# A change to a kernel

A Trainium2 kernel in Tile for eight cores. Each change is traced through the code before it is run; then its result is given, and at the end why.

## The inputs

From the reference program:

~~~python
D_MODEL = 1024
BATCH = 1
SEQ = 256
DEPTH = 1
ATT_HEADS = 8
HEAD_DIM = 64
ATT_WIDTH = ATT_HEADS * HEAD_DIM
MOBA_BLOCK = 256
MOBA_TOPK = 3
Q_CHUNK = 64
ATT_SCALE = 1.0 / math.sqrt(HEAD_DIM)
SSM_WIDTH = D_MODEL // 2
SSM_GROUP = 16
SSM_GROUPS = SSM_WIDTH // SSM_GROUP
SSM_STATE = 64
DT_MIN = 1e-3
DT_MAX = 1e-1
D_FF = 2816
N_ADA = 9
EPS = 1e-6
NEG = -1e30
IN_SPLITS = [ATT_WIDTH, 2 * ATT_WIDTH, 3 * ATT_WIDTH, 3 * ATT_WIDTH + SSM_WIDTH,
             3 * ATT_WIDTH + SSM_WIDTH + D_MODEL]
IN_COLS = 3 * ATT_WIDTH + SSM_WIDTH + 2 * D_MODEL
kernel_name = "hybrid_moba_s5_macaron_adaln"
_first_inputs = setup_float32
_narrow_inputs = setup_float32
~~~

The reference program's inputs, by name, type and shape, before any split over the cores:

~~~text
x: bfloat16 [1, 256, 1024]
c: bfloat16 [1, 1024]
w_ada: bfloat16 [1, 1024, 9216]
b_ada: bfloat16 [1, 9216]
norm_ffn1: bfloat16 [1, 1024]
w_ffn1_in: bfloat16 [1, 1024, 5632]
w_ffn1_out: bfloat16 [1, 2816, 1024]
norm_mix: bfloat16 [1, 1024]
w_in: bfloat16 [1, 1024, 4096]
lam_re: bfloat16 [1, 32, 64]
lam_im: bfloat16 [1, 32, 64]
log_dt: bfloat16 [1, 32]
ssm_b_re: bfloat16 [1, 32, 64, 16]
ssm_b_im: bfloat16 [1, 32, 64, 16]
ssm_c_re: bfloat16 [1, 32, 16, 64]
ssm_c_im: bfloat16 [1, 32, 16, 64]
ssm_d: bfloat16 [1, 512]
w_glu: bfloat16 [1, 512, 512]
b_glu: bfloat16 [1, 512]
w_br_att: bfloat16 [1, 512, 1024]
w_br_ssm: bfloat16 [1, 512, 1024]
w_out: bfloat16 [1, 1024, 1024]
norm_ffn2: bfloat16 [1, 1024]
w_ffn2_in: bfloat16 [1, 1024, 5632]
w_ffn2_out: bfloat16 [1, 2816, 1024]
norm_final: bfloat16 [1024]
~~~

## The kernel

This version passes the check below. Parts that the changes do not touch are left out, as marked.

~~~python
import contextlib
import math
import numpy as np
import concourse.bass as bass
from concourse import mybir
F32 = mybir.dt.float32
BF = mybir.dt.bfloat16
A = mybir.AluOpType
ACTF = mybir.ActivationFunctionType
X = mybir.AxisListType.X
ENG = mybir.EngineType
D = 1024
NH = 352
KD = 8
L = 4
EPS = 1e-6
NKV = 8 + 65
ALL8 = ("core_a", "core_b", "hbm")
SHARED = {"fg", "fth", "fth1", "fa1", "fu", "cm", "send", "gth", "q"}
KORD = (0, 4, 1, 5, 2, 6, 3, 7)
HID = ((0, 128), (128, 128), (256, 96))
def input_shard_spec():
# ... lines 23 to 37 left out
def _bf16(a):
    import ml_dtypes
    return np.asarray(a).astype(ml_dtypes.bfloat16)
def _own_table():
    t = np.zeros((8, 128, 9), dtype=np.float32)
    for r in range(8):
        t[r, :, r] = 1.0
        t[r, :, 8] = 2.0 ** (-(r + 1))
    return t
def _rel_table():
    p = np.arange(128)[:, None]
    k0 = np.arange(128)[None, :]
    k1 = np.arange(256)[None, :]
    ra = np.where(k0 <= p, k0 - p, -1e33)
    rb = np.where(k1 <= p + 128, k1 - (p + 128), -1e33)
    return _bf16(np.concatenate([ra, rb], axis=1).astype(np.float32))
def kernel(tc, ins, outs):
    nc = tc.nc
    PE, V, S, P, SP = nc.tensor, nc.vector, nc.scalar, nc.gpsimd, nc.sync
    out = outs[0]
    RG = [list(range(8))]
# ... lines 59 to 63 left out
    with contextlib.ExitStack() as es:
        W = es.enter_context(tc.sbuf_pool(name="w", bufs=1))
        T = es.enter_context(tc.sbuf_pool(name="tmp", bufs=3))
# ... lines 67 to 71 left out
        def sb(shape, dt=F32, name=None):
            cnt[0] += 1
            if name in SHARED:
                return T.tile(shape, dt, name=f"{name}_{cnt[0]}", tag=name)
            return W.tile(shape, dt, name=f"{name or 't'}_{cnt[0]}", tag=f"{name or 't'}_{cnt[0]}")
        def ps(pool, shape, dt=F32):
            cnt[0] += 1
            tag = {id(psA): "A", id(psB): "B", id(psC): "C", id(psD): "D"}[id(pool)]
            return pool.tile(shape, dt, name=f"ps{tag}_{cnt[0]}", tag=tag)
        def mm(o, l, r, start, stop):
            return PE.matmul(o, l, r, start=start, stop=stop, skip_group_check=True)
        es.enter_context(tc.manual_schedule(engines={ENG.PE, ENG.DVE, ENG.Activation, ENG.Pool, ENG.SP}))
        r0 = sb([128, 8, 2], F32, "r0")
# ... lines 85 to 104 left out
        def xch(dst, src, repeat=None, rearrange=None, sizes=None):
            dst = dst if isinstance(dst, bass.AP) else dst[:]
            sem = cc.sems[semi[0]]
            semi[0] += 1
            kw = dict(repeat=repeat) if repeat else dict(rearrange=rearrange)
            inc = cc.remote_dma_broadcast_einops(dst, src, remote_sem=sem, sizes=sizes, **kw)
            cc.wait_inc(sem, inc, acquire=[dst])
        AG = "R p f -> S p R f"
# ... lines 113 to 116 left out
        def wcols(w, c0, n):
            return w[0].rearrange("(k p) c -> p k c", p=128)[:, :, bass.ds(c0, n)]
        ada_src = ins["w_ada"][0].rearrange("(p k) c -> p k c", p=128)
        wad = [sb([128, 8, n], BF, "wada") for n in (256, 384, 512)]
        def load_ada(i, c0, n, step):
            for k in range(0, 8, step):
                SP.dma_start(out=wad[i][:, k:k + step, :], in_=ada_src[:, k:k + step, bass.ds(spid * n + c0, n)])
        load_ada(0, 0, 256, 4)
        own = sb([128, 9], F32, "own")
        def ffn_in_tile():
            return sb([128, KD, 2, NH], BF, "wfi")
        def load_ffn_in(t, w, ks):
            src = w[0].rearrange("(k p) (u c) -> p k u c", p=128, u=2)
            for kk in ks:
                SP.dma_start(out=t[:, kk, :, :], in_=src[:, kk, :, bass.ds(spid * NH, NH)])
        def load_ffn_out(t, w):
            SP.dma_start(out=t[:, 0, :], in_=w[0, 0:128, :])
            SP.dma_start(out=t[:, 1, :], in_=w[0, 128:256, :])
            SP.dma_start(out=t[0:96, 2, :], in_=w[0, 256:352, :])
        wfi1, wfi2 = ffn_in_tile(), ffn_in_tile()
        wfo1 = sb([128, 3, D], BF, "wfo")
        wfo2 = sb([128, 3, D], BF, "wfo")
# ... lines 139 to 148 left out
        def load_early():
            load_ffn_in(wfi1, ins["w_ffn1_in"], KORD[3:])
            load_ffn_out(wfo1, ins["w_ffn1_out"])
            SP.dma_start(out=own[:], in_=odram[bass.ds(spid, 1), :, :].rearrange("o p c -> p (o c)"))
            load_ada(1, 2048, 384, 2)
            SP.dma_start(out=xo_sb[:], in_=ins["x"][0].rearrange("(h p) d -> p h d", p=128)[:, :, bass.ds(spid * 128, 128)])
        def load_rest():
            for dst, c0 in ((64, 1536 + spid * 64), (128, spid * 64), (192, 512 + spid * 64), (256, 1024 + spid * 64)):
                for k in range(0, 8, 4):
                    SP.dma_start(out=win[:, k:k + 4, dst:dst + 64], in_=wcols(ins["w_in"], c0, 64)[:, k:k + 4])
            for k in range(0, 8, 2):
                SP.dma_start(out=win[:, k:k + 2, 320:448], in_=wcols(ins["w_in"], 2048 + spid * 128, 128)[:, k:k + 2])
            load_win2((0,))
        def load_win2(ks):
            for k in ks:
                SP.dma_start(out=win[:, k:k + 2, 448:576], in_=wcols(ins["w_in"], 3072 + spid * 128, 128)[:, k:k + 2])
        def load_mid():
            load_win2((2, 4, 6))
            SP.dma_start(out=rel[:], in_=rdram[:, :])
            load_glu(0)
        def load_glu(b):
            SP.dma_start(out=wglu[:, b:b + 2, :], in_=ins["w_glu"][0].rearrange("(p b) f -> p b f", b=4)[:, b:b + 2])
        def load_wad2(k, n):
            SP.dma_start(out=wad[2][:, k:k + n, :], in_=ada_src[:, k:k + n, bass.ds(spid * 512 + 5120, 512)])
        def load_l1():
            load_wad2(0, 1)
        def load_l2():
            load_glu(2)
            SP.dma_start(out=bglu[0:1, :], in_=ins["b_glu"][0:1, :])
            for k, n in ((1, 1), (2, 2), (4, 2)):
                load_wad2(k, n)
        def load_g1():
            load_wad2(6, 2)
            for t, w in ((wbra, "w_br_att"), (wbrs, "w_br_ssm")):
                SP.dma_start(out=t[:], in_=ins[w][0].rearrange("(p b) f -> p b f", b=4))
            load_wout((0, 2, 4, 6))
        def load_wout(ks):
            for k in ks:
                SP.dma_start(out=wout[:, k:k + 2], in_=ins["w_out"][0].rearrange("(k p) c -> p k c", p=128)[:, k:k + 2])
        def load_w2(ks):
            load_ffn_in(wfi2, ins["w_ffn2_in"], ks)
        def load_g5():
            SP.dma_start(out=nfb[:], in_=ins["norm_final"].rearrange("(o d) -> o d", o=1)[:, bass.ds(spid * 128, 128)].partition_broadcast(128))
            load_ffn_out(wfo2, ins["w_ffn2_out"])
        idb = sb([128, 128], BF, "idb")
        S.dma_start(out=idb[:], in_=idram[:, :])
# ... lines 195 to 209 left out
        V.memset(ones_b[:], 1.0)
        def warm(n):
            dpt = ps(psD, [128, 512])
            for _ in range(n):
                mm(dpt[:], ones_b[:, 0:128], ones_b[:], True, True)
        warm(11)
        twos = sb([128, 128], BF, "twos")
        V.memset(twos[:], 2.0)
# ... lines 218 to 235 left out
        dum = sb([1, 1], F32, "dum")
        S.activation(xh[:, 0], x_sb[:, 0, :], ACTF.Square, accum_out=ss1[:, 0:1])
        S.activation(cth[:], c_sb[:], ACTF.Tanh, scale=0.5)
        V.scalar_tensor_tensor(ctmp[:], cth[:], 1.0, c_sb[:], A.add, A.mult)
        V.tensor_scalar(csl[:], ctmp[:], 0.5, None, A.mult)
        S.activation(xh[:, 1], x_sb[:, 1, :], ACTF.Square, accum_out=ss1[:, 1:2])
        S.activation(dt[:], prm[:, 4:6], ACTF.Exp)
        idf = sb([128, 128], F32, "idf")
        ms1 = sb([128, 2], F32, "ms1")
# ... lines 245 to 250 left out
        def ada_mm(i, nj):
            p = ps(psC, [128, nj])
            for k0 in (0, 4):
                for j in range(nj):
                    for k in range(k0, k0 + 4):
                        mm(p[:, j:j + 1], wad[i][:, k, j * 128:j * 128 + 128], csl[:, k:k + 1], k == 0 and j == 0, k == 7)
            return p
        def ada_send(p, nj, rbuf):
            e = sb([128, nj], F32, "e")
            V.tensor_copy(e[:], p[:])
            xch(rbuf, e[:], repeat=AG)
        ada_send(ada_mm(0, 2), 2, r0)
        warm(3)
        for h in range(2):
            V.tensor_scalar(xh[:, h, :], x_sb[:, h, :], rs1[:, h:h + 1], None, A.mult)
# ... lines 266 to 285 left out
        def phases():
            MAGIC = 12582912.0
            V.tensor_tensor(la[:], prm[:, 0:2], dt[:], A.mult)
            V.scalar_tensor_tensor(ph[:], prm[:, 2:4], 1.0 / (2 * math.pi), dt[:], A.mult, A.mult)
            for j in range(2):
                S.activation(mag[:, j, :], kv[:, 0:8], ACTF.Exp, scale=la[:, j:j + 1])
            S.activation(dum[:], hpi[0:1, :], ACTF.Silu)
            for j in range(2):
                V.tensor_scalar(tf[:, j, :], kv[:], ph[:, j:j + 1], None, A.mult)
# ... lines 295 to 297 left out
            V.scalar_tensor_tensor(tab[:], tf[:], -1.0, tf[:], A.mult, A.max)
            S.activation(sn[:], tf[:], ACTF.Sin, scale=2 * math.pi * (1 - 1e-7))
            S.activation(cs[:], tab[:], ACTF.Sin, scale=-2 * math.pi * (1 - 1e-7), bias=hpi[:])
        pT = sb([128, 104], F32, "pT")
        pTp = ps(psC, [128, 80], BF)
        tpx = [ps(psB, [128, 4, 256], BF) for _ in range(2)]
        def xtr(h):
            for k in range(8):
                PE.transpose(tpx[k // 4][:, k % 4, h * 128:h * 128 + 128], xh[:, h, k * 128:k * 128 + 128], idb[:])
# ... lines 307 to 309 left out
        V.tensor_copy(pT[:, 0:80], pTp[:])
        warm(1)
        m0 = sb([128, 16], F32, "m0")
        V.tensor_tensor(m0[:], r0[:].rearrange("p r j -> p (r j)"), pT[:, 0:16], A.add)
# ... lines 314 to 316 left out
        for k in KORD:
# ... lines 318 to 320 left out
            else:
                S.activation(hT[k][:], src, ACTF.Identity, scale=gs0[:, k:k + 1], bias=m0[:, k:k + 1])
        phases()
        def rs_sum(recv):
            p = ps(psC, [128, 128])
            for R in range(8):
                mm(p[:], idb[:], recv[:, R, :], R == 0, R == 7)
            return p
        def sn_sqa(xn):
            sq = sb([128, 128], BF, "sq")
            S.activation(sq[:], xn, ACTF.Square)
            return sq
        def sn_sqm(sq):
            sp = ps(psC, [128, 1])
            mm(sp[:], sq[:], ones_b[:, 0:1], True, True)
            return sp
        def sn_spay(sp, rsx):
            spay = sb([128, 1], F32, "spay")
            V.tensor_scalar(spay[:], sp[:], 1.0 / D, EPS / 8, A.mult, A.add)
            xch(rsx, spay[:], repeat=AG)
        def norm_ms(rsx):
            ms = sb([128, 1], F32, "msr")
            V.tensor_reduce(ms[:], rsx[:, :, 0], X, A.add)
            rs = sb([128, 1], F32, "rsr")
            P.tensor_tensor(rs[:], ms[:], half[:, 0:1], A.pow)
            return ms, rs
        def norm_dg(mr, std):
            ms, rs = mr
            stdb = None
            if std:
                stdb = sb([128, 128], BF, "stdb")
                V.tensor_scalar(stdb[:], ones_b[:, 0:128], ms[:], rs[:], A.mult, A.mult)
            dg = sb([128, 128], F32, "dg")
            P.tensor_scalar(dg[:], idf[:], rs[:], 0.0, A.mult, A.add)
            return dg, stdb, rs
        def norm_a(rsx, std):
            return norm_dg(norm_ms(rsx), std)
        def norm_b(dgs, rbc, srow):
            dg, stdb, _ = dgs
            bp = ps(psC, [128, 256])
            if stdb is not None:
                mm(bp[:, 128:256], stdb[:], idb[:], True, True)
            mm(bp[:, 0:128], onef[:], dg[:], True, True)
            if stdb is not None:
                S.copy(srow, bp[:, 128:256])
            S.copy(rbc, bp[:, 0:128])
        TT = sb([128, 2, 2, 2, 65], F32, "TT")
# ... lines 368 to 372 left out
        st = [dict(), dict()]
        x0T = sb([128, 256], F32, "x0T")
        x1 = [sb([128, 128], F32, "x1") for _ in range(2)]
        ada1 = sb([128, 24], F32, "ada1")
        acts = [sb([128, 3, 128], BF, "act") for _ in range(2)]
        gu1 = [None, None]
        gu1[0] = [ps(psA, [128, 2, 128]) for _ in HID]
        def ffn1_in(h, ks):
            for k in ks:
                for i, (o, n) in enumerate(HID):
                    for u in range(2):
                        mm(gu1[h][i][:n, u, :], wfi1[:, k, u, o:o + n], hT[k][:, h * 128:h * 128 + 128],
                           k == 0 and u == 0, k == KD - 1)
        def ffn1_act(h):
            for i, (o, n) in enumerate(HID):
                th = sb([128, 128], BF, "fth1")
                S.activation(th[:n], gu1[h][i][:n, 0], ACTF.Silu)
                V.tensor_tensor(acts[h][:n, i, :], th[:n], gu1[h][i][:n, 1], A.mult)
        th1 = []
        def ffn1_th():
            for i, (o, n) in enumerate(HID):
                th = sb([128, 128], BF, "fth1")
                th1.append(th)
                S.activation(th[:n], gu1[1][i][:n, 0], ACTF.Silu)
        def ffn1_am(i):
            n = HID[i][1]
            V.tensor_tensor(acts[1][:n, i, :], th1[i][:n], gu1[1][i][:n, 1], A.mult)
        def evac(send, yps, act=False):
            S.copy(send[:, 0:3, :], yps[0][:])
            (S.copy if act else V.tensor_copy)(send[:, 3:6, :], yps[1][:])
            S.copy(send[:, 6:8, :], yps[2][:])
        def ffn1_evac(h):
            st[h]["send"] = send = sb([128, 8, 128], BF, "send")
            evac(send, yps1[h], h == 0)
        def ffn1_xch(h):
            xch(rE1[h], st[h]["send"][:], rearrange="R p S f -> S p R f")
        yps1 = [[], []]
        CH = ((0, 3), (3, 3), (6, 2))
        def ffn1_out(h, cs_):
            for ci in cs_:
                m0_, mn = CH[ci]
                yp = ps(psA if h == 0 or ci == 2 else psB, [128, mn, 128])
                yps1[h].append(yp)
                for m4 in range(mn):
                    m = m0_ + m4
                    for i, (o, n) in enumerate(HID):
                        mm(yp[:, m4, :], wfo1[:n, i, m * 128:m * 128 + 128], acts[h][:n, i, :], i == 0, i == 2)
        def ffn1_out_i(is_):
            if not yps1[1]:
                yps1[1].extend(ps(psA, [128, CH[ci][1], 128]) for ci in range(3))
            for i in is_:
                n = HID[i][1]
                for ci, (m0_, mn) in enumerate(CH):
                    for m4 in range(mn):
                        mm(yps1[1][ci][:, m4, :], wfo1[:n, i, (m0_ + m4) * 128:(m0_ + m4 + 1) * 128], acts[1][:n, i, :],
                           i == 0 and m4 == 0, i == 2)
# ... lines 429 to 443 left out
        def rb(h):
            return rbc2[:, h * 128:h * 128 + 128]
# ... lines 446 to 463 left out
        def mx_sqa(h):
            st[h]["sqt"] = sn_sqa(x1[h][:])
        def mx_sqm(h):
            st[h]["ssp"] = sn_sqm(st[h]["sqt"])
        def mx_spay(h):
            sn_spay(st[h]["ssp"], rE2s[h])
        def shift2_row():
            p = ps(psC, [1, 192])
            for k in range(KD):
                mm(p[:], rE2[0][:, k, 128:129], win[:, k, 64:256], k == 0, k == KD - 1)
            S.copy(shr[0:1, 64:256], p[:])
            S.copy(shr[0:1, 0:64], p[:, 0:64])
        def shift2_col():
            st[0]["pc"] = pc = ps(psC, [64, 1])
            for k in range(KD):
                mm(pc[:], win[:, k, 256:320], rE2[0][:, k, 128:129], k == 0, k == KD - 1)
        def shift2_cpy():
            V.tensor_copy(shc[0:64, 0:1], st[0]["pc"][:])
        def gate(h, g, ks):
            for k in ks:
                mm(st[h]["gp"][:, g], win[:, k, 320 + 128 * g:448 + 128 * g], rE2[h][:, k, 0:129 - h], k == 0, k == KD - 1)
        def m_u(h):
            st[h]["up"] = up = ps(psA, [128, 128])
            for k in range(KD):
                mm(up[:], win[:, k, 0:128], rE2[h][:, k, 0:128], k == 0, False)
        def m_qk(h):
            st[h]["qk"] = qk = ps(psA, [128, 128])
            for k in range(KD):
                mm(qk[:], win[:, k, 128:256], rE2[h][:, k, 0:128], k == 0, False)
        def m_v(h):
            st[h]["vp"] = vp = ps(psB, [128, 64])
            for k in range(KD):
                mm(vp[:], rE2[h][:, k, 0:128], win[:, k, 256:320], k == 0, k == KD - 1)
        def m_stats(h):
            st[h]["dgs"] = norm_a(rE2s[h], True)
        def ms_a(h):
            st[h]["mr"] = norm_ms(rE2s[h])
        def ms_b(h):
            st[h]["dgs"] = norm_dg(st[h]["mr"], True)
        def m_bc(h):
            norm_b(st[h]["dgs"], rb(h), srow2[h][:])
        def m_shift(h):
            mm(st[h]["up"][:], shr[:, 0:128], srow2[h][:], False, True)
            mm(st[h]["qk"][:], shr[:, 128:256], srow2[h][:], False, True)
        def m_gate(h, g, ks=range(KD)):
            if "gp" not in st[h]:
                st[h]["gp"] = ps(psD if h else psA, [128, 2, 129 - h])
            gate(h, g, ks)
        def m_u2(h):
            for ip in range(2):
                hp = slice(64 * ip, 64 * ip + 64)
                V.tensor_tensor(
                    u2[h][hp],
                    st[h]["up"][hp].rearrange("p (m q i) -> p i q m", q=2, i=2)[:, ip],
                    rb(h)[hp].rearrange("p (m q i) -> p i q m", q=2, i=2)[:, ip],
                    A.mult,
                )
        def m_kt(h):
            V.tensor_tensor(kT[:, h * 128:h * 128 + 128], st[h]["qk"][64:128], rb(h)[64:128], A.mult)
        def m_vq(h):
            rsq = sb([128, 1], F32, "rsq")
            st[h]["rsq"] = rsq
            S.activation(rsq[:], st[h]["dgs"][2][:], ACTF.Copy, scale=0.125)
            S.activation(vt[:, h, :], st[h]["vp"][:], ACTF.Copy, scale=st[h]["dgs"][2][:])
        def m_q(h):
            S.copy(qT[h][:], st[h]["qk"][0:64])
        def m_wp(h):
            st[h]["wp"] = wp = ps(psB, [128, 4, 32])
            for ri in range(2):
                for j in range(2):
                    for q in range(2):
                        mm(wp[:, ri * 2 + j, :], WinT[q][:, ri, j, :], u2[h][:, q, :], q == 0, q == 1)
        def m_P(h):
            lo = 32 * h
            Pm = sb([128, 2, 4, 32], F32, "Pm")
            st[h]["Pm"] = Pm
            V.tensor_tensor(
                Pm[:], st[h]["wp"][:].unsqueeze(1).broadcast_to([128, 2, 4, 32]),
                TT[:, :, :, :, 1 + lo:33 + lo].rearrange("p a r j m -> p a (r j) m"), A.mult)
        def m_zin(h):
            Pm = st[h]["Pm"]
            V.tensor_tensor(zin[h][:, :, 1:33].rearrange("p (a j) m -> p a j m", a=2), Pm[:, :, 0:2, :], Pm[:, :, 2:4, :], A.add)
        def m_scan(h):
            V.tensor_tensor_scan(
                z[h][:].rearrange("p a m -> p (a m)"), d0[:].rearrange("p r j m -> p (r j m)"),
                zin[h][:].rearrange("p a m -> p (a m)"), 0.0, A.mult, A.add)
        def m_carry():
            V.tensor_copy(zin[1][:, :, 0:1], z[0][:, :, 32:33])
        def m_Q(h):
            lo = 32 * h
            Qm = sb([128, 2, 4, 32], F32, "Qm")
            st[h]["Qm"] = Qm
            V.tensor_tensor(
                Qm[:], z[h][:, :, 0:32].unsqueeze(1).broadcast_to([128, 2, 4, 32]),
                TT[:, :, :, :, lo:32 + lo].rearrange("p a r j m -> p a (r j) m"), A.mult)
        def m_X(h):
            Qm = st[h]["Qm"]
            Xs = sb([128, 2, 2, 32], BF, "Xs")
            V.tensor_tensor(Xs[:], Qm[:, :, 0:2, :], Qm[:, :, 2:4, :], A.add)
            st[h]["Xs"] = Xs
        def m_gr(h):
            for g in range(2):
                m_gr1(h, g)
        def m_gr1(h, g):
            V.tensor_tensor(gr[h][:, g], st[h]["gp"][:, g, 0:128], rb(h), A.mult)
            if h == 0:
                V.tensor_scalar(shc[:, 1 + g:2 + g], st[h]["gp"][:, g, 128:129], 0.5, None, A.mult)
        def m_sp(h):
            nk = 128 * (h + 1)
            st[h]["sp"] = sp = ps(psB, [128, 256])
            mm(sp[:, :nk], qT[h][:], kT[:, :nk], True, True)
        def m_sc(h):
            nk = 128 * (h + 1)
            st[h]["sc"] = sc = sb([128, 256], F32, "sc")
            rl = rel[:, 0:128] if h == 0 else rel[:, 128:384]
            V.scalar_tensor_tensor(sc[:, :nk], st[h]["sp"][:, :nk], st[h]["rsq"][:], rl, A.mult, A.add)
        def m_max(h):
            nk = 128 * (h + 1)
            st[h]["nmx"] = nmx = sb([128, 1], F32, "nmx")
            V.tensor_reduce(nmx[:], st[h]["sc"][:, :nk], X, A.max, negate=True)
        def m_exp(h):
            nk = 128 * (h + 1)
            st[h]["pr"] = pr = sb([128, 256], BF, "pr")
            st[h]["sm"] = sm = sb([128, 1], F32, "sm")
            S.activation(pr[:, :nk], st[h]["sc"][:, :nk], ACTF.Exp, bias=st[h]["nmx"][:], accum_out=sm[:])
        def m_rec(h):
            V.reciprocal(st[h]["sm"][:], st[h]["sm"][:])
        def m_pn(h):
            nk = 128 * (h + 1)
            st[h]["pn"] = pn = sb([128, 256], BF, "pn")
            V.tensor_scalar(pn[:, :nk], st[h]["pr"][:, :nk], st[h]["sm"][:], None, A.mult)
        def m_ypD(h):
            st[h]["yp"] = yp = ps(psC, [128, 2, 32])
            mm(yp[:].rearrange("p q m -> p (q m)"), Dd[:], u2[h][:].rearrange("p q m -> p (q m)"), True, False)
            mm(yp[:].rearrange("p q m -> p (q m)"), Dm[:, 0, :], u2[h][:].rearrange("p q m -> p (q m)"), False, False)
            mm(yp[:, 1, :], Dm[:, 1, :], u2[h][:, 0, :], False, False)
        def m_ypX(h):
            yp, Xs = st[h]["yp"], st[h]["Xs"]
            for qi in range(2):
                for ri in range(2):
                    for j in range(2):
                        mm(yp[:, qi, :], CAblk[:, ri, j, 2 * qi:2 * qi + 2, :].rearrange("p s c -> p (s c)"), Xs[:, ri, j, :],
                           False, ri == 1 and j == 1)
        def m_g1(h):
            ypf = st[h]["yp"][:].rearrange("p q m -> p (q m)")
            st[h]["ypf"] = ypf
            st[h]["g1"] = g1 = sb([128, 64], F32, "g1")
            S.activation(g1[:], ypf, ACTF.Square)
        def m_g2(h):
            st[h]["g2"] = g2 = sb([128, 64], F32, "g2")
            V.tensor_scalar(g2[:], st[h]["g1"][:], 0.044715, 1.0, A.mult, A.add)
        def m_g3(h):
            st[h]["g3"] = g3 = sb([128, 64], F32, "g3")
            V.tensor_tensor(g3[:], st[h]["g2"][:], st[h]["ypf"], A.mult)
        def m_g4(h):
            st[h]["g4"] = g4 = sb([128, 64], F32, "g4")
            S.activation(g4[:], st[h]["g3"][:], ACTF.Tanh, scale=math.sqrt(2 / math.pi))
        def m_yg(h):
            yg = sb([128, 64], BF, "yg")
            V.scalar_tensor_tensor(yg[:], st[h]["g4"][:], 1.0, st[h]["ypf"], A.add, A.mult)
            for i in range(2):
                xch(rS[h][:, 4 * i:4 * i + 4], yg[64 * i:64 * i + 64, :], repeat="R (c b) f -> S (R c) b f", sizes={"b": 4})
        def m_pt(h):
            nk = 128 * (h + 1)
            pn = st[h]["pn"]
            pt = ps(psB if h else psD, [128, 256], BF)
            for kb in range(h + 1):
                PE.transpose(pt[:, kb * 128:kb * 128 + 128], pn[:, kb * 128:kb * 128 + 128], idb[:])
            st[h]["pts"] = pts = sb([128, 256], BF, "pts")
            S.copy(pts[:, :nk], pt[:, :nk])
        def m_yt(h):
            pts = st[h]["pts"]
            yt = ps(psC, [64, 128])
            for kb in range(h + 1):
                mm(yt[:], vt[:, kb, :], pts[:, kb * 128:kb * 128 + 128], kb == 0, kb == h)
            ya = sb([64, 128], BF, "ya")
            S.activation(ya[:], yt[:], ACTF.Identity, bias=shc[0:64, 0:1])
            xch(rA[h], ya[:], repeat="R (c b) f -> S (R c) b f", sizes={"b": 4})
        def m_gth(h, g):
                S.activation(gth[h][:, g], gr[h][:, g], ACTF.Tanh, scale=0.5, bias=shc[:, 1 + g:2 + g])
        def m_tsg(h):
            P.tensor_scalar(tsg[h][:], gth[h][:, 1], 1.0, 1.0, A.mult, A.add)
        def merge_z(h, ms):
            rSv = rS[h][:].rearrange("p (i b) f -> p b i f", i=2)
            if ms[0] == 0:
                st[h]["zt"] = sb([128, 4, 128], BF, "zt")
            zt = st[h]["zt"]
            for m2 in ms:
                zp = ps(psA if m2 == 0 else psB, [128, 2, 128])
                for mi in range(2):
                    mt = 2 * m2 + mi
                    mm(zp[:, mi, :], bglu[:].rearrange("o (p t) -> o t p", t=4)[:, mt], twos[:], True, False)
                    for b in range(4):
                        mm(zp[:, mi, :], wglu[:, b].rearrange("k (p t) -> k t p", t=4)[:, mt], rSv[:, b], False, b == 3)
                S.activation(zt[:, 2 * m2:2 * m2 + 2], zp[:], ACTF.Tanh, scale=0.25)
        def merge_a(h):
            st[h]["ap"] = ap_ = ps(psA, [128, 128])
            for b in range(4):
                mm(ap_[:], wbra[:, b, :], rA[h][:, b, :], b == 0, b == 3)
        def merge_ys(h, bs):
            rSv = rS[h][:].rearrange("p (i b) f -> p b i f", i=2)
            zt = st[h]["zt"]
            if bs[0] == 0:
                st[h]["ys"] = sb([128, 4, 2, 64], BF, "ys")
            ys = st[h]["ys"]
            b0, b1 = bs[0], bs[1] + 1
            V.tensor_tensor(
                ys[:, b0:b1], zt[:, b0:b1, :].rearrange("p b (i f) -> p b i f", i=2), rSv[:, b0:b1], A.mult)
        def merge_s(h, part):
            ys = st[h].get("ys")
            if part == 0:
                st[h]["sp2"] = ps(psB if h == 0 else psA, [128, 2, 2, 32])
            sp_ = st[h]["sp2"]
            rSv = rS[h][:].rearrange("p (i b) f -> p b i f", i=2)
            for b in range(4):
                if part == 0:
                    mm(sp_[:].rearrange("p i q m -> p i (q m)"), wbrs[:, b, :], rSv[:, b], b == 0, False)
                else:
                    mm(sp_[:].rearrange("p i q m -> p (i q m)"), wbrs[:, b, :], ys[:, b].rearrange("p i f -> p (i f)"), False, b == 3)
        def merge_ma(h):
            st[h]["ma"] = ma = sb([128, 128], F32, "ma")
            V.scalar_tensor_tensor(ma[:], gth[h][:, 0], 1.0, st[h]["ap"][:], A.add, A.mult)
        def merge_mg(h):
            msx = sb([128, 32, 2, 2], F32, "msx")
            V.tensor_tensor(
                msx[:].rearrange("p m q i -> p i q m"),
                st[h]["sp2"][:], tsg[h][:].rearrange("p (m q i) -> p i q m", q=2, i=2), A.mult)
            mg = sb([128, 128], BF, "mg")
            V.scalar_tensor_tensor(mg[:], st[h]["ma"][:], 4.0, msx[:].rearrange("p m q i -> p (m q i)"), A.mult, A.add)
            xch(rE4[h], mg[:], repeat=AG)
        scr = sb([1, 1], F32, "scr")
        x2 = [sb([128, 128], F32, "x2") for _ in range(2)]
        x2t = [sb([128, 128], F32, "x2t") for _ in range(2)]
        x1g = [sb([128, 128], F32, "x1g") for _ in range(2)]
        def mo_pay(h):
            p = ps(psC, [128, 128])
            for k in range(KD):
                mm(p[:], wout[:, k, :], rE4[h][:, k, :], k == 0, k == KD - 1)
            st[h]["p2"] = p
            pay = sb([128, 128], BF, "pay")
            V.scalar_tensor_tensor(pay[:], p[:], gg3[:], x1g[h][:], A.mult, A.add)
            xch(rE5[h][:, :, 0:128], pay[:], repeat=AG)
        def mo_x2(h):
            V.scalar_tensor_tensor(x2[h][:], st[h]["p2"][:], gt2[:], x1[h][:], A.mult, A.add)
        def mo_sqa(h):
            st[h]["sqt"] = sn_sqa(x2[h][:])
        def mo_sqm(h):
            st[h]["ssp"] = sn_sqm(st[h]["sqt"])
        def mo_spay(h):
            sn_spay(st[h]["ssp"], rE5s[h])
        rbc3 = [sb([128, 128], F32, "rbc3") for _ in range(2)]
        shc3 = sb([128, 6], F32, "shc3")
        def shift3_cpy(i):
            o, n = HID[i]
            V.tensor_copy(shc3[:n, i:i + 4:3], st[0]["gus"][i][:n, :, 128])
        act2 = [sb([128, 3, 128], BF, "act2") for _ in range(2)]
        def ffn2_mm(h, i):
            o, n = HID[i]
            nt = 129 - h
            gu = ps(psB if h == 1 and i < 2 else psA, [128, 2, nt])
            st[h].setdefault("gus", []).append(gu)
            for u in range(2):
                for k in range(KD):
                    mm(gu[:n, u, :], wfi2[:, k, u, o:o + n], rE5[h][:, k, 0:nt], k == 0 and u == 0, k == KD - 1)
        def ffn2_nb(h):
            norm_b(st[h]["dg3"], rbc3[h][:], None)
        def ffn2_stats(h):
            st[h]["dg3"] = norm_a(rE5s[h], False)
        def ffn2_fg(h, is_):
            gs = st[h].setdefault("gs", [])
            for i in is_:
                n = HID[i][1]
                g = sb([128, 2, 128], BF, "fg")
                gs.append(g)
                V.tensor_tensor(g[:n], st[h]["gus"][i][:n, :, 0:128], rbc3[h][:n].unsqueeze(1).broadcast_to([n, 2, 128]), A.mult)
        def ffn2_as(h):
            gs, ths = st[h]["gs"], []
            for i, (o, n) in enumerate(HID):
                th = sb([128, 128], BF, "fth")
                ths.append(th)
                S.activation(th[:n], gs[i][:n, 0], ACTF.Silu, bias=shc3[:n, i:i + 1])
            for i, (o, n) in enumerate(HID):
                V.scalar_tensor_tensor(act2[h][:n, i, :], gs[i][:n, 1], shc3[:n, 3 + i:4 + i], ths[i][:n], A.add, A.mult)
        def ffn2_out(h):
            send = sb([128, 8, 128], BF, "send")
            yps = [ps(psA if h else psC if m0_ == 6 else psB, [128, mn, 128]) for m0_, mn in CH]
            for i, (o, n) in enumerate(HID):
                for yp, (m0_, mn) in zip(yps, CH):
                    mm(yp[:].rearrange("p s f -> p (s f)"), act2[h][:n, i, :], wfo2[:n, i, m0_ * 128:(m0_ + mn) * 128], i == 0, i == 2)
            evac(send, yps)
            xch(rE6[h], send[:], rearrange="R p S f -> S p R f")
        gt3b = sb([128, 128], F32, "gt3b")
        gn3b = sb([128, 128], F32, "gn3b")
        for h in range(2):
            P.memset(rE7s[h][:, 8:9], EPS)
        x2n = [sb([128, 128], F32, "x2n") for _ in range(2)]
        def x2_t(h):
            xtp = ps(psC, [128, 128])
            mm(xtp[:], x2[h][:], idf[:], True, True)
            S.copy(x2t[h][:], xtp[:])
        def final_send(h, p=None):
            p = p or rs_sum(rE6[h])
            t = sb([128, 128], F32, "x3t")
            t2 = sb([128, 128], F32, "x3t")
            V.tensor_tensor(t[:], p[:], gn3b[:], A.mult)
            V.tensor_tensor(t2[:], p[:], gt3b[:], A.mult)
            pay = sb([128, 128], BF, "pay3")
            V.tensor_tensor(pay[:], t[:], x2n[h][:], A.add)
            xch(rE7[h], pay[:], repeat=AG)
            x3 = sb([128, 128], F32, "x3")
            V.tensor_tensor(x3[:], t2[:], x2t[h][:], A.add)
            sq = sb([128, 128], F32, "sq3")
            spay = sb([128, 1], F32, "spay3")
            S.activation(sq[:], x3[:], ACTF.Square, scale=1.0 / 32, accum_out=spay[:])
            xch(rE7s[h][:, 0:8], spay[:], repeat=AG)
        def final_out(h):
            t = sb([128, 1], F32, "ssr")
            V.tensor_reduce(t[:], rE7s[h][:, :, 0], X, A.add)
            rs = sb([128, 1], F32, "rsr")
            P.tensor_tensor(rs[:], t[:], half[:, 0:1], A.pow)
            o = sb([128, 8, 128], BF, "send")
            V.tensor_scalar(o[:, 0:6], rE7[h][:, 0:6], rs[:, 0:1], None, A.mult)
            S.activation(o[:, 6:8], rE7[h][:, 6:8], ACTF.Copy, scale=rs[:, 0:1])
            if h == 0:
                SP.dma_start(out=out[0, 0:128, :], in_=o[:].rearrange("p r f -> p (r f)"))
                return
            SP.dma_start(out=out[0, h * 128:h * 128 + 128, 0:768], in_=o[:, 0:6].rearrange("p r f -> p (r f)"))
            S.dma_start(out=out[0, h * 128:h * 128 + 128, 768:1024], in_=o[:, 6:8].rearrange("p r f -> p (r f)"))
        ffn1_in(0, KORD)
        ffn1_act(0)
        V.memset(win[0:1, 0, 64:65], 0.0)
        load_rest()
        gu1[1] = [ps(p_, [128, 2, 128]) for p_ in (psB, psB, psC)]
        ffn1_in(1, KORD[:4])
        pTp2 = ps(psC, [128, 24], BF)
        PE.transpose(pTp2[:], tpar2[:], idb[0:24, 0:24])
        V.tensor_tensor(ar[:], mag[:], cs[:, :, 0:8], A.mult)
        V.tensor_tensor(ai[:], mag[:], sn[:, :, 0:8], A.mult)
        lr, li = prm[:, 0:2], prm[:, 2:4]
        q1, q2, q3, q4, q5, q6, nr = (sb([128, 2], F32, "qq") for _ in range(7))
        V.tensor_scalar(nr[:], ar[:, :, 4], 1.0, None, A.subtract)
        ni = ai[:, :, 4]
        V.tensor_tensor(q1[:], lr, lr, A.mult)
        V.tensor_tensor(q2[:], li, li, A.mult)
        V.tensor_tensor(q1[:], q1[:], q2[:], A.add)
        V.reciprocal(q1[:], q1[:])
        V.tensor_tensor(q3[:], nr[:], lr, A.mult)
        V.tensor_tensor(q4[:], ni, li, A.mult)
        V.tensor_tensor(q3[:], q3[:], q4[:], A.add)
        V.tensor_tensor(q3[:], q3[:], q1[:], A.mult)
        V.tensor_tensor(q5[:], ni, lr, A.mult)
        V.tensor_tensor(q6[:], nr[:], li, A.mult)
        V.tensor_tensor(q5[:], q5[:], q6[:], A.subtract)
        V.tensor_tensor(q5[:], q5[:], q1[:], A.mult)
        ffn1_out(0, (0, 1, 2))
        ffn1_evac(0)
        ffn1_xch(0)
        V.tensor_copy(pT[:, 80:104], pTp2[:])
        ap1 = ada_mm(1, 3)
        ctp = ps(psC, [128, 2, 2, 16], BF)
        for ri in range(2):
            for j in range(2):
                PE.transpose(ctp[:, ri, j, :], cc_sb[:, ri, j].rearrange("c g p -> c (g p)"), idb[0:16, 0:16])
        ada_send(ap1, 3, r1)
        ntm = sb([128, 6, 8], F32, "ntm")
        ohb = own[:, 0:8].unsqueeze(1)
        nvec = sb([128, 6], F32, "nvec")
        V.tensor_tensor(ntm[:, 0:3], pT[:, 80:104].rearrange("p (n k) -> p n k", k=8), ohb.broadcast_to([128, 3, 8]), A.mult)
        V.tensor_tensor(ntm[:, 3:6], pT[:, 16:40].rearrange("p (n k) -> p n k", k=8), ohb.broadcast_to([128, 3, 8]), A.mult)
        V.tensor_reduce(nvec[:], ntm[:], X, A.add)
        nown = nvec
        b1 = sb([128, 1], F32, "b1")
        V.tensor_scalar(b1[:], nvec[:, 5:6], 1.0, None, A.add)
        ctn = sb([128, 2, 2, 16], F32, "ctn")
        V.tensor_copy(ctn[:, 0], ctp[:, 0])
        V.tensor_scalar(ctn[:, 1], ctp[:, 1], -1.0, None, A.mult)
        bb = sb([128, 2, 2, 16], F32, "bb")
        tm = [sb([128, 2, 16], F32, "tm") for _ in range(2)]
        fre = q3[:].unsqueeze(2).broadcast_to([128, 2, 16])
        fim = q5[:].unsqueeze(2).broadcast_to([128, 2, 16])
        V.tensor_tensor(tm[0][:], b_sb[:, 0], fre, A.mult)
        V.tensor_tensor(tm[1][:], b_sb[:, 1], fim, A.mult)
        V.tensor_tensor(bb[:, 0], tm[0][:], tm[1][:], A.subtract)
        V.tensor_tensor(tm[0][:], b_sb[:, 1], fre, A.mult)
        V.tensor_tensor(tm[1][:], b_sb[:, 0], fim, A.mult)
        V.tensor_tensor(bb[:, 1], tm[0][:], tm[1][:], A.add)
        tp = ps(psA, [128, 256], BF)
        for h in range(2):
# ... lines 852 to 856 left out
        def cm(u, a):
            return u.unsqueeze(2).broadcast_to(shp), a.unsqueeze(3).broadcast_to(shp)
        def blk(dst, src, cp=P.tensor_copy):
            for j in range(2):
                for g2 in range(2):
                    hp = slice(64 * g2, 64 * g2 + 64)
                    c0 = 16 * (2 * j + g2)
                    cp(dst(hp, j, c0), src(hp, j))
        CAc = sb([128, 2, 2, 4, 16], BF, "CAc")
        ct5 = [sb(shp, F32, f"cmv{i}") for i in range(4)]
        for i, (ri, a) in enumerate(((0, ar), (1, ai), (1, ar), (0, ai))):
            ub, ab = cm(ctn[:, ri], a[:, :, 4:8])
            P.tensor_tensor(ct5[i][:], ub, ab, A.mult)
        P.tensor_tensor(CAc[:, 0], ct5[0][:], ct5[1][:], A.add)
        P.tensor_tensor(CAc[:, 1], ct5[2][:], ct5[3][:], A.subtract)
        ffn1_th()
        a1t = sb([128, 3, 8], F32, "a1t")
        a1o = sb([128, 3], F32, "a1o")
        V.tensor_tensor(a1t[:], r1[:].rearrange("p r j -> p (r j)").rearrange("p (v k) -> p v k", k=8), ohb.broadcast_to([128, 3, 8]), A.mult)
        V.tensor_tensor(sh2b, r1[:].rearrange("p r j -> p (r j)")[:, 8:16], pT[:, 24:32], A.add)
        V.tensor_reduce(a1o[:], a1t[:], X, A.add)
        ffn1_am(0)
        gt1 = sb([128, 1], F32, "gt1")
        V.tensor_scalar(gt1[:], a1o[:, 0:1], nvec[:, 3:4], 0.5, A.add, A.mult)
        gsc2 = sb([128, 1], F32, "gsc2")
        V.scalar_tensor_tensor(gsc2[:], a1o[:, 2:3], b1[:], nown[:, 0:1], A.add, A.mult)
        x0g = sb([128, 256], F32, "x0g")
        gg2 = sb([128, 1], F32, "gg2")
        P.tensor_scalar(x0g[:], x0T[:], gsc2[:], 0.0, A.mult, A.add)
        mx_pay(0)
        ffn1_am(2)
        ffn1_out_i((0, 1))
        mx_sqa(0)
        mx_sqm(0)
        ffn1_out_i((2,))
        Gc = sb([128, 2, 2, 4, 16], BF, "Gc")
        ct4 = [sb(shp, F32, f"cmul{i}") for i in range(4)]
        for i, (u, a) in enumerate(((bb[:, 0], ar), (bb[:, 1], ai), (bb[:, 0], ai), (bb[:, 1], ar))):
            ub, ab = cm(u, a[:, :, 0:4])
            V.tensor_tensor(ct4[i][:], ub, ab, A.mult)
            if i == 2:
                mx_spay(0)
        ffn1_evac(1)
        ffn1_xch(1)
        ms_a(0)
        V.memset(win[0:1, 2, 448:449], 0.0)
        V.memset(rel[0:1, 0:1], 0.0)
        V.memset(wglu[0:1, 0, 0:1], 0.0)
        load_mid()
        V.tensor_tensor(Gc[:, 0], ct4[0][:], ct4[1][:], A.subtract)
        V.tensor_tensor(Gc[:, 1], ct4[2][:], ct4[3][:], A.add)
        shift2_row()
        ms_b(0)
        d0 = sb([128, 2, 2, 33], F32, "d0")
        for ri in range(2):
            V.tensor_copy(d0[:, ri], mag[:, :, 7:8].broadcast_to([128, 2, 33]))
        V.memset(d0[:, :, :, 0:1], 0.0)
        blk(lambda hp, j, c0: Gblk[hp, :, j, 0:4, c0:c0 + 16], lambda hp, j: Gc[hp, :, j], S.copy)
        dcf = sb([128, 1], F32, "dcf")
        V.tensor_copy(dcf[:], dcol[:])
        Dd = sb([128, 128], BF, "Dd")
        V.tensor_scalar(Dd[:], idb[:], dcf[:], None, A.mult)
        blk(lambda hp, j, c0: Cblk[hp, :, j, c0:c0 + 16], lambda hp, j: ctn[hp, :, j])
        m_u(0)
        m_qk(0)
        m_bc(0)
        wtp = ps(psA, [128, 2, 2, 2, 128], BF)
        for q in range(2):
            for ri in range(2):
                for j in range(2):
                    PE.transpose(wtp[:, q, ri, j, :], Gblk[:, ri, j, 2 * q:2 * q + 2, :].rearrange("p s c -> p (s c)"), idb[:])
        WinT = [sb([128, 2, 2, 128], BF, "WinT") for _ in range(2)]
        m_shift(0)
        S.copy(WinT[0][:], wtp[:, 0])
        m_u2(0)
        V.tensor_copy(WinT[1][:], wtp[:, 1])
        mx_pay(1, 0)
        V.memset(wad[2][0:1, 0, 0:1], 0.0)
        load_l1()
        mx_pay(1, 1)
        m_v(0)
        dps = ps(psC, [128, 4, 64])
        def mix_d(bis):
            for bi in bis:
                s0 = 3 - bi
                n = 0
                for ri in range(2):
                    for j in range(2):
                        mm(dps[:, bi, :], Gblk[:, ri, j, s0:s0 + 2, :].rearrange("p s c -> p (s c)"), Cblk[:, ri, j, :], n == 0, n == 3)
                        n += 1
        shift2_col()
        m_wp(0)
        m_q(0)
        mix_d((0, 1))
        shift2_cpy()
        mx_sqa(1)
        m_vq(0)
        P.tensor_scalar(rel[:], rel[:], own[:, 8:9], 0.0, A.mult, A.add)
        m_P(0)
        m_kt(0)
        mx_sqm(1)
        mx_spay(1)
        V.memset(wglu[0:1, 2, 0:1], 0.0)
        load_l2()
        m_sp(0)
        mix_d((2, 3))
        blk(lambda hp, j, c0: CAblk[hp, :, j, :, c0:c0 + 16], lambda hp, j: CAc[hp, :, j])
        Dm = sb([128, 2, 128], BF, "Dm")
        S.copy(Dm[:].rearrange("p a b -> p (a b)"), dps[:].rearrange("p a b -> p (a b)"))
        S.activation(dum[:], hpi[0:1, :], ACTF.Exp)
        m_zin(0)
        m_u(1)
        m_qk(1)
        m_scan(0)
        m_sc(0)
        ms_a(1)
        m_Q(0)
        m_X(0)
        m_max(0)
        m_carry()
        ms_b(1)
        m_ypD(0)
        m_ypX(0)
        m_v(1)
        m_exp(0)
        m_g1(0)
        m_bc(1)
        m_gate(0, 0)
        m_rec(0)
        m_g2(0)
        m_shift(1)
        m_pn(0)
        m_g3(0)
        m_g4(0)
        m_u2(1)
        m_yg(0)
        m_pt(0)
        m_gate(0, 1, range(6))
        m_q(1)
        V.memset(wad[2][0:1, 6, 0:1], 0.0)
        V.memset(wbra[0:1, 0, 0:1], 0.0)
        V.memset(wout[0:1, 0, 0:1], 0.0)
        load_g1()
        m_kt(1)
        m_wp(1)
        m_gate(0, 1, (6, 7))
        m_yt(0)
        m_vq(1)
        m_P(1)
        m_gate(1, 0)
        m_sp(1)
        m_gr1(0, 0)
        m_ypD(1)
        m_zin(1)
        m_gr1(0, 1)
        m_gth(0, 1)
        m_gth(0, 0)
        m_tsg(0)
        merge_z(0, (0,))
        m_scan(1)
        m_Q(1)
        m_X(1)
        m_ypX(1)
        V.memset(wfi2[0:1, 0, 0, 0:1], 0.0)
        load_w2((0,))
        m_g1(1)
        m_sc(1)
        merge_z(0, (1,))
        ap2 = ada_mm(2, 4)
        merge_ys(0, (0, 1))
        m_g2(1)
        m_g3(1)
        m_g4(1)
        m_max(1)
        m_yg(1)
        m_exp(1)
        ada_send(ap2, 4, r2)
        merge_ys(0, (2, 3))
        merge_a(0)
        merge_s(0, 0)
        m_gate(1, 1)
        merge_s(0, 1)
        merge_ma(0)
        m_rec(1)
        m_gr1(1, 0)
        m_pn(1)
        merge_mg(0)
        V.memset(wfi2[0:1, 1, 0, 0:1], 0.0)
        load_w2((1, 2))
        m_gr1(1, 1)
        m_pt(1)
        m_gth(1, 1)
        m_tsg(1)
        merge_z(1, (0,))
        m_yt(1)
        merge_z(1, (1,))
        V.memset(wfi2[0:1, 3, 0, 0:1], 0.0)
        load_w2((3,))
        ada2 = sb([128, 32], F32, "ada2")
        V.tensor_tensor(ada2[:], r2[:].rearrange("p r j -> p (r j)"), pT[:, 40:72], A.add)
        a2t = sb([128, 4, 8], F32, "a2t")
        a2o = sb([128, 4], F32, "a2o")
        V.tensor_tensor(a2t[:], ada2[:].rearrange("p (v k) -> p v k", k=8), ohb.broadcast_to([128, 4, 8]), A.mult)
        V.tensor_copy(sh3b, ada2[:, 8:16])
        V.tensor_reduce(a2o[:], a2t[:], X, A.add)
        gt2 = sb([128, 1], F32, "gt2")
        V.tensor_scalar(gt2[:], a2o[:, 0:1], 0.125, None, A.mult)
        gsc3 = sb([128, 1], F32, "gsc3")
        V.scalar_tensor_tensor(gsc3[:], a2o[:, 2:3], 1.0, nown[:, 1:2], A.add, A.mult)
        gg3 = sb([128, 1], F32, "gg3")
        V.tensor_tensor(gg3[:], gsc3[:], gt2[:], A.mult)
        dg3 = sb([128, 128], F32, "dg3")
        P.tensor_scalar(dg3[:], idf[:], a2o[:, 3:4], 0.5, A.mult, A.mult)
        S.activation(x1g[0][:], x1[0][:], ACTF.Copy, scale=gsc3[:])
        m_gth(1, 0)
        merge_ys(1, (0, 1))
        merge_ys(1, (2, 3))
        merge_s(1, 0)
        mo_pay(0)
        V.memset(wfi2[0:1, 4, 0, 0:1], 0.0)
        load_w2((4, 5))
        V.tensor_copy(scr[:], tsg[1][0:1, 0:1])
        merge_a(1)
        merge_s(1, 1)
        merge_ma(1)
        merge_mg(1)
        V.memset(wfi2[0:1, 6, 0, 0:1], 0.0)
        load_w2((6, 7))
        mo_x2(0)
        mo_sqa(0)
        mo_sqm(0)
        mo_spay(0)
        S.activation(x1g[1][:], x1[1][:], ACTF.Copy, scale=gsc3[:])
        gtp = ps(psC, [128, 128])
        mm(gtp[:], onef[:], dg3[:], True, True)
        x2_t(0)
        S.copy(gt3b[:], gtp[:])
        S.activation(dum[:], hpi[0:1, :], ACTF.Silu)
        ffn2_stats(0)
        ffn2_mm(0, 0)
        mo_pay(1)
        V.memset(nfb[0:1, 0:1], 0.0)
        load_g5()
        mo_x2(1)
        mo_sqa(1)
        ffn2_mm(0, 1)
        ffn2_nb(0)
        mo_sqm(1)
        mo_spay(1)
        ffn2_mm(0, 2)
        for i in range(3):
            shift3_cpy(i)
            ffn2_fg(0, (i,))
        ffn2_stats(1)
        ffn2_as(0)
        ffn2_mm(1, 0)
        ffn2_nb(1)
        ffn2_mm(1, 1)
        ffn2_mm(1, 2)
        ffn2_fg(1, (0, 1, 2))
        ffn2_as(1)
        ffn2_out(0)
        x2_t(1)
        P.tensor_tensor(gn3b[:], gt3b[:], nfb[:], A.mult)
        for h in range(2):
            P.tensor_tensor(x2n[h][:], x2t[h][:], nfb[:], A.mult)
        ffn2_out(1)
        final_send(0)
        warm(2)
        final_send(1)
        final_out(0)
        final_out(1)
~~~

## The check

Each version is built for the chip and then run in the instruction-level simulator with its race detector on. The run must end, and the outputs must be finite and agree with the reference within bounds. A version can fail by a data race, a semaphore race, a deadlock, NaN or inf, wrong values, a read of memory that it has not written, or a refusal by the build. The simulator fills memory that was never written with NaN and refuses most reads of bytes that still belong to an earlier tile. Tile gives a tile its slot at its first write; tiles of one tag take their slots in the order in which the code first writes them, while other ready work may be reordered; a deadlock over slots is found when the kernel is built.

## Change 1, to the kernel above

~~~diff
--- before.py
+++ after.py
@@ -643,7 +643,7 @@
                 S.activation(gth[h][:, g], gr[h][:, g], ACTF.Tanh, scale=0.5, bias=shc[:, 1 + g:2 + g])
         def m_tsg(h):
             P.tensor_scalar(tsg[h][:], gth[h][:, 1], 1.0, 1.0, A.mult, A.add)
-        def merge_z(h, ms):
+        def merge_z(h, ms, act=True):
             rSv = rS[h][:].rearrange("p (i b) f -> p b i f", i=2)
             if ms[0] == 0:
                 st[h]["zt"] = sb([128, 4, 128], BF, "zt")
@@ -655,7 +655,11 @@
                     mm(zp[:, mi, :], bglu[:].rearrange("o (p t) -> o t p", t=4)[:, mt], twos[:], True, False)
                     for b in range(4):
                         mm(zp[:, mi, :], wglu[:, b].rearrange("k (p t) -> k t p", t=4)[:, mt], rSv[:, b], False, b == 3)
-                S.activation(zt[:, 2 * m2:2 * m2 + 2], zp[:], ACTF.Tanh, scale=0.25)
+                st[h][f"zp{m2}"] = zp
+                if act:
+                    merge_zt(h, m2)
+        def merge_zt(h, m2):
+            S.activation(st[h]["zt"][:, 2 * m2:2 * m2 + 2], st[h][f"zp{m2}"][:], ACTF.Tanh, scale=0.25)
         def merge_a(h):
             st[h]["ap"] = ap_ = ps(psA, [128, 128])
             for b in range(4):
@@ -683,11 +687,13 @@
         def merge_ma(h):
             st[h]["ma"] = ma = sb([128, 128], F32, "ma")
             V.scalar_tensor_tensor(ma[:], gth[h][:, 0], 1.0, st[h]["ap"][:], A.add, A.mult)
-        def merge_mg(h):
+        def merge_mg(h, mid=None):
             msx = sb([128, 32, 2, 2], F32, "msx")
             V.tensor_tensor(
                 msx[:].rearrange("p m q i -> p i q m"),
                 st[h]["sp2"][:], tsg[h][:].rearrange("p (m q i) -> p i q m", q=2, i=2), A.mult)
+            if mid:
+                mid(1)
             mg = sb([128, 128], BF, "mg")
             V.scalar_tensor_tensor(mg[:], st[h]["ma"][:], 4.0, msx[:].rearrange("p m q i -> p (m q i)"), A.mult, A.add)
             xch(rE4[h], mg[:], repeat=AG)
@@ -1021,28 +1027,29 @@
         load_w2((0,))
         m_g1(1)
         m_sc(1)
-        merge_z(0, (1,))
+        merge_z(0, (1,), False)
         ap2 = ada_mm(2, 4)
         merge_ys(0, (0, 1))
         m_g2(1)
         m_g3(1)
         m_g4(1)
+        merge_zt(0, 1)
         m_max(1)
         m_yg(1)
+        V.memset(wfi2[0:1, 1, 0, 0:1], 0.0)
+        load_w2((1, 2))
         m_exp(1)
         ada_send(ap2, 4, r2)
         merge_ys(0, (2, 3))
         merge_a(0)
         merge_s(0, 0)
-        m_gate(1, 1)
         merge_s(0, 1)
         merge_ma(0)
         m_rec(1)
-        m_gr1(1, 0)
-        m_pn(1)
-        merge_mg(0)
-        V.memset(wfi2[0:1, 1, 0, 0:1], 0.0)
-        load_w2((1, 2))
+        merge_mg(0, m_pn)
+        V.memset(wfi2[0:1, 3, 0, 0:1], 0.0)
+        load_w2((3,))
+        m_gate(1, 1)
         m_gr1(1, 1)
         m_pt(1)
         m_gth(1, 1)
@@ -1050,15 +1057,16 @@
         merge_z(1, (0,))
         m_yt(1)
         merge_z(1, (1,))
-        V.memset(wfi2[0:1, 3, 0, 0:1], 0.0)
-        load_w2((3,))
         ada2 = sb([128, 32], F32, "ada2")
         V.tensor_tensor(ada2[:], r2[:].rearrange("p r j -> p (r j)"), pT[:, 40:72], A.add)
         a2t = sb([128, 4, 8], F32, "a2t")
         a2o = sb([128, 4], F32, "a2o")
+        m_gr1(1, 0)
         V.tensor_tensor(a2t[:], ada2[:].rearrange("p (v k) -> p v k", k=8), ohb.broadcast_to([128, 4, 8]), A.mult)
         V.tensor_copy(sh3b, ada2[:, 8:16])
         V.tensor_reduce(a2o[:], a2t[:], X, A.add)
+        V.memset(wfi2[0:1, 4, 0, 0:1], 0.0)
+        load_w2((4, 5))
         gt2 = sb([128, 1], F32, "gt2")
         V.tensor_scalar(gt2[:], a2o[:, 0:1], 0.125, None, A.mult)
         gsc3 = sb([128, 1], F32, "gsc3")
@@ -1073,11 +1081,9 @@
         merge_ys(1, (2, 3))
         merge_s(1, 0)
         mo_pay(0)
-        V.memset(wfi2[0:1, 4, 0, 0:1], 0.0)
-        load_w2((4, 5))
         V.tensor_copy(scr[:], tsg[1][0:1, 0:1])
+        merge_s(1, 1)
         merge_a(1)
-        merge_s(1, 1)
         merge_ma(1)
         merge_mg(1)
         V.memset(wfi2[0:1, 6, 0, 0:1], 0.0)
@@ -1092,17 +1098,18 @@
         x2_t(0)
         S.copy(gt3b[:], gtp[:])
         S.activation(dum[:], hpi[0:1, :], ACTF.Silu)
-        ffn2_stats(0)
-        ffn2_mm(0, 0)
+        warm(3)
         mo_pay(1)
         V.memset(nfb[0:1, 0:1], 0.0)
         load_g5()
         mo_x2(1)
         mo_sqa(1)
-        ffn2_mm(0, 1)
-        ffn2_nb(0)
+        ffn2_stats(0)
+        ffn2_mm(0, 0)
         mo_sqm(1)
         mo_spay(1)
+        ffn2_nb(0)
+        ffn2_mm(0, 1)
         ffn2_mm(0, 2)
         for i in range(3):
             shift3_cpy(i)
~~~

### Trace

1. Hunks in order.
 - `merge_z` gains `act=True`. It stores `st[h]["zp0"]` or `["zp1"]`, and the Tanh moves into `merge_zt`, which touches `zt` and the zp bank (psA or psB).
 - `merge_mg` gains `mid`, called with 1 between the `msx` and `mg` writes.
 - In the half-1 stretch, `merge_z(0, (1,), False)` is followed later by `merge_zt(0, 1)`. `load_w2((1, 2))` and `load_w2((3,))` move up with their memsets. `m_gate(1, 1)` moves after `merge_mg(0, m_pn)`, and the separate `m_pn(1)` and `m_gr1(1, 0)` go.
 - `m_gr1(1, 0)` reappears before the `a2t` product, and `load_w2((4, 5))` comes after the `a2o` reduction.
 - `merge_s(1, 1)` and `merge_a(1)` swap.
 - `warm(3)` (psD) is added. `ffn2_stats(0)` and `ffn2_mm(0, 0)` move behind `mo_sqa(1)`. `ffn2_nb(0)` moves behind `mo_spay(1)`, and `ffn2_mm(0, 1)` follows it.

2. Is `zt[:, 2:4]` of half 0 written before it is read? `merge_ys(0, (0, 1))` has b0=0, b1=2 and reads `zt[:, 0:2]`, written by the default path of `merge_z(0, (0,))`. `merge_zt(0, 1)` writes 2:4 after `m_g4(1)`, and `merge_ys(0, (2, 3))` reads 2:4 afterwards. The key `zp1` is set in the deferred call itself. Half 1 uses `act=True`, so both its writes stay in place. Closed.

3. Does the longer life of zp1 block psB? The pool sizes are left out. At most two psB tiles need to be live here. First writes in order are wp(1), sp(1), zp1(0), sp2(0), pt(1), zp1(1).
 - wp(1) is last read by `m_P(1)` and sp(1) by `m_sc(1)`, both before zp1(0) is written.
 - With two slots, sp2(0) at `merge_s(0, 0)` stands beside zp1(0), whose last read `merge_zt` is already earlier in the code.
 - pt(1) comes after that same read. zp1(1) comes after sp2(0)'s last read, the `msx` product inside `merge_mg(0, m_pn)`.
 Two simultaneous tiles were already in use (`tpx`, and gu1[1] with two psB), so no extra slot is demanded. No first write waits on a read that stands later in the code.

4. Could the engine order form a cycle around `merge_zt`? ACT runs `m_g1(1)`, `m_g4(1)`, `merge_zt`, `m_exp(1)`. `m_g4` waits for VectorE's `m_g2`/`m_g3`, behind `merge_ys(0, (0, 1))`, which needs only the earlier Tanh of zp0. `merge_zt` waits for PE matmuls placed earlier. PE's `merge_s(0, 1)` needs VectorE's `ys`, which needs `merge_zt`; all edges point backwards in code order. Closed.

5. `m_pn` through `mid(1)`: it reads `st[1]["pr"]` and `["sm"]`. `m_exp(1)` wrote both and `m_rec(1)` inverted `sm` just before `merge_mg`. `pn` has its own tag. `m_pt(1)` reads it afterwards. `msx` and `mg` do not share bytes with `pn`. `merge_mg(1)` leaves `mid` None. Closed.

6. `m_gate(1, 1)` starts a second group in gp(1), the same psD bank as g=0. Does its start harm g=0, which is now still unread? `m_gate(1, 0)` finished with k=7 earlier on the same PE queue; the Trainium skill's PSUM page says a start clears written bits over the bank and not the data, and that matmuls complete in program order. No later matmul adds to g=0, so its values survive for `m_gr1(1, 0)`. Both VectorE reads stand after the gate, and Tile orders same-bank accesses of two engines, so no collision remains.

7. Does each half of `gr[1]` precede its reader? `m_gr1(1, 1)` precedes `m_gth(1, 1)`. `m_gr1(1, 0)` precedes the `a2t` product, and `m_gth(1, 0)` follows the x1g copy. `merge_ma(1)` reads `gth[1][:, 0]` later still. `shc` was filled by the h=0 calls. Closed.

8. The wfi2 loads: memset and load pairs are now k=0; 1 with (1, 2); 3 with (3); 4 with (4, 5); 6 with (6, 7). All eight k are loaded once, each memset precedes its DMA into the same bytes, and the DMA overwrites the memset zero. The first wfi2 reader is `ffn2_mm(0, 0)`, now later. SP order still rises, and no memset waits on a later load. Nothing is lost.

9. The exchange indices come from `semi` in code order. Before: yg(1) twice, ada r2, mg(0), yt(1), pay(0), mg(1), spay(0), pay(1), spay(1). After: the same sequence. The moved pieces contain no `xch`. So each semaphore keeps its exchange and every core runs the same order. Closed.

10. `merge_s(1, 1)` before `merge_a(1)`: sp2(1) was first written by `merge_s(1, 0)`, and ap(1) still follows zp0(1) and sp2(1) in psA, so the allocation order is unchanged. `ys` of half 1 is complete by then. They lie in separate banks; `merge_ma(1)` still follows both.

11. `warm(3)`: it takes psD, with gp(1) as the previous holder. Its last reader `m_gr1(1, 0)` is far earlier, even if psD has one slot. It writes [128, 512] fp32, exactly 2048 bytes or one bank, from `ones_b`, set at the start. Nobody reads the tile, and the later `warm(2)` only follows on the same engine. Closed.

12. psC in the tail, assuming two slots: p2(0), ssp(0), gtp, xtp(0), p2(1), ssp(1), bp(0).
 - gtp is read by `S.copy(gt3b...)` before p2(1) is written; xtp(0) is read inside `x2_t(0)` before ssp(1).
 - bp(0) takes p2(1)'s slot; both readers of p2(1), the pay and `mo_x2(1)`, precede `ffn2_nb(0)`.
 - ssp(1) is read by `mo_spay(1)`, also before.
 psA receives gu(0, 0), gu(0, 1), gu(0, 2) in the old order, after zp0(1), sp2(1) and ap(1) are consumed. Three tiles were already held together there by `yps1[1]`. Closed.

13. Data of the tail: `ffn2_nb(0)` uses `st[0]["dg3"]`, set by `ffn2_stats(0)` earlier in the code. `rbc3[0]` is written before `ffn2_fg(0, ...)`. `gus` is appended in order 0, 1, 2, so `shift3_cpy(i)` picks the right tile. Deferring the rE5s[0] reader behind `mo_pay(1)` needs only rE4[1], sent earlier by all cores, so no cross-core cycle appears.

14. Weighing: no fault was followed to a failure. The riskiest new access is the late read of gp(1) g=0 after the start of g=1 in its bank, closed by `m_gate(1, 0)` having ended with `k == KD - 1` and by clears touching bits only. Next is the deferred zp1, closed by `merge_zt(0, 1)` standing before `merge_ys(0, (2, 3))` and before pt(1). The remaining doubt is the left-out pool sizes and exchange setup. The forecast is a pass.

Verdict before the run: it passes the check (chance of passing: 90 in 100).

### Result

The version passed the check.

## Why change 1 passed

A near version read memory that it had not written, or went out of bounds:

~~~text
concourse.bass_interp.WorkerFailure: Worker process crashed during simulation: 1 (exit code 1), 2 (exit code 1), 3 (exit code 1), 4 (exit code 1), 5 (exit code 1), 6 (exit code 1), 7 (exit code 1), 8 (exit code 1)
Worker 1 raised RuntimeError: Attempt to read data for sbuf tensor gr_129_388 (id: 123) accessed memory that's uninitialized
(The other workers' errors are in this exception's `raised`, and on stderr.)
~~~

From that version to this one:

~~~diff
--- before.py
+++ after.py
@@ -1058,5 +1058,4 @@
         m_yt(1)
         merge_z(1, (1,))
-        m_gth(1, 0)
         ada2 = sb([128, 32], F32, "ada2")
         V.tensor_tensor(ada2[:], r2[:].rearrange("p r j -> p (r j)"), pT[:, 40:72], A.add)
@@ -1078,4 +1077,5 @@
         P.tensor_scalar(dg3[:], idf[:], a2o[:, 3:4], 0.5, A.mult, A.mult)
         S.activation(x1g[0][:], x1[0][:], ACTF.Copy, scale=gsc3[:])
+        m_gth(1, 0)
         merge_ys(1, (0, 1))
         merge_ys(1, (2, 3))
~~~

The change could most easily have broken at `gr[1][:, 0]`. It removes `m_gr1(1, 0)` from its old place before `m_pn(1)` and puts it back just before the `a2t` product. Its reader is `m_gth(1, 0)`, whose line is `S.activation(gth[h][:, g], gr[h][:, g], ACTF.Tanh, ...)`.

The passing version calls `m_gth(1, 0)` after `S.activation(x1g[0][:], x1[0][:], ACTF.Copy, scale=gsc3[:])`, so the write by `V.tensor_tensor(gr[h][:, g], ...)` comes first in the code and the read depends on it. `merge_ma(1)`, which needs `gth[1][:, 0]`, comes later still.

The near version differs only in that call. It stands right after `merge_z(1, (1,))`, before `m_gr1(1, 0)`. At that point only `gr[1][:, 1]` has been written, so no write precedes the read for Tile to order it after, and the simulator finds NaN-filled bytes. Its message names a `gr` tensor as "uninitialized". It does not name the reading instruction, but `m_gth` is the only printed reader of `gr`, and this call is the only line moved.

The rule comes from the language's dependency tracking, which follows the order in which the code is traced, and from the message: a read needs its write earlier in the code.

The trace in hindsight. The forecast was right. Step 7 decided it: "`m_gr1(1, 0)` precedes the `a2t` product, and `m_gth(1, 0)` follows the x1g copy." Step 14 ranked other places as riskiest, the late read of gp(1) and the deferred zp1, and gave `gr` no weight.

Step 11's "`ones_b`, set at the start" rests on a tile in left-out lines; only its memset is printed. Steps 3 and 12 assume pool sizes from left-out lines. The pass settles those doubts for the build and simulator: slots sufficed and no cycle arose. On a chip, not run. Step 14 is false in one word: it calls the read of gp(1) g=0 after the start of g=1 a "new access", but before the change `m_gate(1, 1)` already stood ahead of `m_gr1(1, 0)`, and the change only moves that read later in the code. Step 4's "needs only the earlier Tanh of zp0" leaves out `rS[0]`, which `merge_ys` also reads; the zp0 matmuls before that Tanh already read it, so the step's conclusion stands.

To carry over. When a change moves the producer of one slice of a tile later, find every reader of that slice and check that each still stands after the write in the code, since a write of the other slice does not cover it.
